# A change to a kernel

A Trainium2 kernel in raw Bass. Each change is traced through the code before it is run; then its result is given, and at the end why.

## The inputs

From the reference program:

~~~python
D_MODEL = 1024
BATCH = 1
SEQ = 256
DEPTH = 2
DEC_BATCH = 8
DEC_SEQ = 8
PAST_LEN = 2048
PAGE_SIZE = 128
D_RNN = D_MODEL
N_RNN_HEADS = 16
RNN_BLOCK = D_RNN // N_RNN_HEADS
RG_CONV_W = 4
RG_C = 8.0
D_CONV = D_MODEL
CC_CONV_W = 31
D_FF = 2816
N_EXPERTS = 8
TOP_K = 2
D_FF_EXPERT = 1408
N_DENSE = (DEPTH + 1) // 2
N_MOE = DEPTH // 2
D_IN = 2 * D_RNN + 2 * D_CONV + 2 * D_MODEL
EPS = 1e-6
kernel_name = "hybrid_rglru_conformer_adaln_moe_step"
_drawn_inputs = setup_inputs
def setup_inputs(seed: int = 0) -> dict:
    key = jax.random.key(seed)
    ks = iter(jax.random.split(key, 48))
    nrm = lambda shape, s: jax.random.normal(next(ks), shape, jnp.float32) * s
    D = D_MODEL
    u = jax.random.uniform(next(ks), (DEPTH, D_RNN), jnp.float32, 0.9, 0.999)
    a0 = u ** (1.0 / RG_C)
    rg_lambda = jnp.log(a0) - jnp.log1p(-a0)
    return {
        "x_prompt": nrm((BATCH, SEQ, D), 1.0),
        "x_sample": nrm((DEC_BATCH, DEC_SEQ, D), 1.0),
        "c_prompt": nrm((BATCH, D), 1.0),
        "c_sample": nrm((DEC_BATCH, D), 1.0),
        "state_rglru_h": nrm((DEPTH, DEC_BATCH, D_RNN), 0.5),
        "state_rglru_conv": nrm((DEPTH, DEC_BATCH, RG_CONV_W - 1, D_RNN), 1.0),
        "state_cconv": nrm((DEPTH, DEC_BATCH, CC_CONV_W - 1, D_CONV), 0.5),
        "ada_w": nrm((DEPTH, D, 6 * D), 0.5 * D ** -0.5),
        "ada_b": nrm((DEPTH, 6 * D), 0.02),
        "norm1_g": 1.0 + nrm((DEPTH, D), 0.02),
        "norm2_g": 1.0 + nrm((DEPTH, D), 0.02),
        "w_in": nrm((DEPTH, D, D_IN), D ** -0.5),
        "rg_conv_w": nrm((DEPTH, RG_CONV_W, D_RNN), RG_CONV_W ** -0.5),
        "rg_conv_b": nrm((DEPTH, D_RNN), 0.02),
        "rg_wa": nrm((DEPTH, N_RNN_HEADS, RNN_BLOCK, RNN_BLOCK), RNN_BLOCK ** -0.5),
        "rg_ba": nrm((DEPTH, D_RNN), 0.02),
        "rg_wx": nrm((DEPTH, N_RNN_HEADS, RNN_BLOCK, RNN_BLOCK), RNN_BLOCK ** -0.5),
        "rg_bx": nrm((DEPTH, D_RNN), 0.02),
        "rg_lambda": rg_lambda,
        "w_branch_a": nrm((DEPTH, D_RNN, D), D_RNN ** -0.5),
        "cc_dw_w": nrm((DEPTH, CC_CONV_W, D_CONV), CC_CONV_W ** -0.5),
        "cc_dw_b": nrm((DEPTH, D_CONV), 0.02),
        "cc_ln_g": 1.0 + nrm((DEPTH, D_CONV), 0.02),
        "cc_ln_b": nrm((DEPTH, D_CONV), 0.02),
        "w_branch_b": nrm((DEPTH, D_CONV, D), D_CONV ** -0.5),
        "b_branch_b": nrm((DEPTH, D), 0.02),
        "w_out": nrm((DEPTH, D, D), D ** -0.5),
        "ffn_w_gate": nrm((N_DENSE, D, D_FF), D ** -0.5),
        "ffn_w_up": nrm((N_DENSE, D, D_FF), D ** -0.5),
        "ffn_w_down": nrm((N_DENSE, D_FF, D), D_FF ** -0.5),
        "moe_router_w": nrm((N_MOE, D, N_EXPERTS), D ** -0.5),
        "moe_router_b": nrm((N_MOE, N_EXPERTS), 0.01),
        "moe_w_gate": nrm((N_MOE, N_EXPERTS, D, D_FF_EXPERT), D ** -0.5),
        "moe_w_up": nrm((N_MOE, N_EXPERTS, D, D_FF_EXPERT), D ** -0.5),
        "moe_w_down": nrm((N_MOE, N_EXPERTS, D_FF_EXPERT, D), D_FF_EXPERT ** -0.5),
        "final_norm_g": 1.0 + nrm((D,), 0.02),
    }
def setup_inputs(seed=0):
    import zlib
    import numpy as np
    out = dict(_drawn_inputs(seed))
    spreads = {}
    factors = {'rg_ba': 8.0, 'rg_bx': 3.862, 'final_norm_g': 2.953}
    for name, (base, spread) in spreads.items():
        noise = np.random.default_rng([zlib.crc32(name.encode()), seed]).standard_normal(out[name].shape)
        drawn = base * np.exp(spread * noise) if base else spread * noise
        out[name] = __import__('jax').numpy.asarray(drawn.astype(out[name].dtype))
    for name, factor in factors.items():
        out[name] = (out[name] * factor).astype(out[name].dtype)
    return out
~~~

## The kernel

This version passes the check below. Parts that the changes do not touch are left out, as marked.

~~~python
from contextlib import ExitStack
import concourse.bass as bass
from concourse import mybir
F32 = mybir.dt.float32
F32R = mybir.dt.float32r
BF16 = mybir.dt.bfloat16
I32 = mybir.dt.int32
ALU = mybir.AluOpType
ACT = mybir.ActivationFunctionType
AX = mybir.AxisListType
P = 128
DEPTH = 2
D = 1024
NT = D // P
TP = 256
NB, TS = 8, 8
T = TP + NB * TS
NSEQ = 1 + NB
KR, KC = 4, 31
PR, PC = KR - 1, KC - 1
XR_W = PR + TP + NB * (PR + TS)
U_W = PC + TP + NB * (PC + TS)
NF = 2816 // P
# ... lines 24 to 28 left out
RING = 4
PER_LAYER = 48 + 8 + 8 + 8
DENSE = 3 * NF
C_LAYER = (0, PER_LAYER + DENSE)
NCHUNK = 2 * PER_LAYER + DENSE
NSLICE = 12
MCH = 8 * 352
MRAW, MSPL = 4, 3
# ... lines 37 to 42 stand in the diff
_n = 0
for _l in range(DEPTH):
    for _name, _w in (("n1g", NT), ("n2g", NT), ("rgw", KR * NT), ("rgb", NT), ("ba", NT), ("bx", NT),
                      ("lam", NT), ("ccw", KC * NT), ("ccb", NT), ("lng", NT), ("lnb", NT), ("bbb", NT),
                      ("adab", 48), ("h0", NT * NB)):
# ... lines 48 to 60 left out
def build(nc, stream, ada, moe, cols_d, cst_d, wrg_d, x_d, rc_d, cc_d, y_o, h_o, rc_o, cc_o):
    with ExitStack() as ctx:
        def sem(name):
            return ctx.enter_context(nc.semaphore(name))
        at = [16512]
        def place(name, shape, dt, offset=None):
            size = 2 if dt == BF16 else 4
            for n in shape[1:]:
                size *= n
            if offset is None:
                offset = at[0]
                at[0] += (size + 31) // 32 * 32
            return nc.alloc_sbuf_tensor_at(name, shape, dt, offset=offset)
# ... lines 74 to 81 left out
        mod = [place(f"mod{l}", [P, 48, NSEQ], F32) for l in range(DEPTH)]
        modrow = place("modrow", [P, 512], F32)
# ... lines 84 to 89 stand in the diff
        ebi = place("ebi", [P, NBLK], I32)
        o_xn = at[0]
# ... lines 92 to 94 left out
        tmp = place("tmp", [P, RING, T], F32)
# ... lines 96 to 100 left out
        o_arena = at[0]
        gy = place("gy", [P, NT, T], F32)
        sga = place("sga", [P, NT, T], F32)
        upad = place("upad", [P, NT, U_W], F32)
        o_xr = at[0]
        xrp = place("xrp", [P, NT, XR_W], F32)
        th = place("th", [P, NT, T], F32, o_xr)
        o_xc = at[0]
        xc = place("xc", [P, NT, T], F32)
        sgb = place("sgb", [P, NT, T], F32, o_xc)
        o_a = at[0]
# ... lines 112 to 114 left out
        bb = place("bb", [P, NT, T], F32)
        q_lo = place("q_lo", [P, NT, T], F32R, o_b)
        o_v = at[0]
        v = place("v", [P, NT, T], F32)
        assert o_v + 18432 <= 229344, o_v
# ... lines 120 to 126 stand in the diff
        mhi = place("mhi", [P, MSPL, MCH], F32R, o_arena)
        mlo = place("mlo", [P, MSPL, MCH], F32R, o_arena + MSPL * MCH * 4)
        assert o_arena + 2 * MSPL * MCH * 4 <= o_b
        hn_tok = place("hn_tok", [P, 3, 3, D], BF16, o_v)
# ... lines 131 to 153 left out
        def cv(name, l, w):
            n = _COL[name, l] if l is not None else _COL[name]
            return cols[:, n:n + w]
# ... lines 157 to 161 left out
        rc_in = sem("rc_in")
        raw_landed = [sem(f"raw_landed{i}") for i in range(RING)]
        hi_ready = sem("hi_ready")
        lo_ready = sem("lo_ready")
# ... lines 166 to 172 stand in the diff
        mod_copied = sem("mod_copied")
        mod_ready = sem("mod_ready")
        csil_ready = sem("csil_ready")
        pad_ready = sem("pad_ready")
# ... lines 177 to 182 left out
        norm_ready = sem("norm_ready")
        rg_done = sem("rg_done")
        rg_sig = sem("rg_sig")
        rg_exp = sem("rg_exp")
        rg_sq = sem("rg_sq")
# ... lines 188 to 193 stand in the diff
        m_ready = sem("m_ready")
        dve_c = sem("dve_c")
# ... lines 196 to 234 left out
        def samples(ap):
            return ap[:, TP:T].rearrange("p (b t) -> p b t", b=NB)
        def samples8(buf):
            return buf[:, :, TP:T].rearrange("p i (b t) -> p i b t", b=NB)
        def bc_t(ap):
            return ap.unsqueeze(2).broadcast_to([P, NB, TS])
        def stages(l):
            c = C_LAYER[l]
            return dict(gg=c, xr=c + 16, yr=c + 24, ga=c + 32, ba=c + 40, gb=c + 48, bb=c + 56, wo=c + 64,
                        gu=c + 72, dn=c + 72 + 2 * NF)
# ... lines 245 to 251 stand in the diff
        R_REL, R_M = 560, 560 + 3 * NBLK * NE
        block = ctx.enter_context(nc.Block())
        @block.sync
        def _(e):
# ... lines 256 to 267 stand in the diff
            for c in range(RING):
                chunk(c, c)
            e.dma_start(wrg[:], wrg_d[0]).then_inc(wrg_in, 16)
            def run(c0, n):
                k, r = n // 4, n % 4
                if k:
                    with e.Fori(0, k) as g:
                        for j in range(4):
                            e.wait_ge(lo_ready, g * 4 + (c0 + j - RING + 1))
                            chunk(c0 + j, g * 4 + (c0 + j))
                for j in range(4 * k, n):
                    e.wait_ge(lo_ready, c0 + j - RING + 1)
                    chunk(c0 + j, c0 + j)
            def states(l):
                for i in range(NT):
                    for buf, h, src in ((xrp, PR, rc_d), (upad, PC, cc_d)):
# ... lines 284 to 292 stand in the diff
                e.wait_ge(st_ready, 2 * l + 2)
                e.dma_start(h_o[l], hlast[:]).then_inc(out_done, 16)
                e.wait_ge(tmp_used, T_BASE[l] + 16)
                e.dma_start(cc_o[l, :, :, 0, :], upad[:, :, TP:TP + PC]).then_inc(out_done, 16)
                for i in range(NT):
                    e.dma_start(cc_o[l, :, i, 1:NSEQ, :], upad[:, i, PC + TP:].rearrange(
                        "p (b t) -> p b t", b=NB)[:, :, TS:TS + PC]).then_inc(out_done, 16)
# ... lines 300 to 303 left out
            e.dma_start(adas[1][0][:], ada[NSLICE]).then_inc(ada_landed[0], 16)
# ... lines 305 to 307 left out
            e.wait_ge(norm_ready, 2 * NT)
            e.dma_start(adas[1][1][:], ada[NSLICE + 1]).then_inc(ada_landed[1], 16)
            with e.Fori(0, 5) as g:
                for h in range(2):
                    for j in range(4):
                        c = st0["gu"] + 4 + 4 * h + j
                        e.wait_ge(lo_ready, g * 8 + (c - RING + 1))
                        chunk(c, g * 8 + c)
                    e.wait_ge(ada_rows, g * 2 + (NSLICE + h + 1))
                    e.dma_start(adas[1][h][:], ada[g * 2 + (NSLICE + h + 2)]).then_inc(ada_landed[h], 16)
            run(st0["dn"], NF)
            run(st1["gg"], 4)
            e.wait_ge(chunk_done, st1["gg"])
# ... lines 321 to 324 left out
            e.wait_ge(chunk_done, NCHUNK)
# ... lines 326 to 340 left out
            for i in range(NT):
                e.wait_ge(y_out, i + 1)
                e.dma_start(y_o[:, i, :], bb[:, i, :]).then_inc(out_done, 16)
            e.wait_ge(out_done, DEPTH * STORES + 16 * NT)
        @block.gpsimd
        def _(e):
# ... lines 347 to 349 left out
            def low(c_static, c):
                s = c_static % RING
                e.wait_ge(hi_ready, c + 1)
                e.tensor_tensor(wlo[:, s, :], raw[:, s, :], whi[:, s, :].bitcast(F32), ALU.subtract
                                ).then_inc(lo_ready, 1)
            def run(c0, n):
                k = n // 4
                with e.Fori(0, k) as g:
                    for j in range(4):
                        low(c0 + j, g * 4 + (c0 + j))
                for c in range(c0 + 4 * k, c0 + n):
                    low(c, c)
            def pads():
                e.memset(upad[:, :, 0:PC], 0.0).then_inc(pad_ready, 1)
# ... lines 364 to 376 stand in the diff
                e.tensor_tensor(mlo[:, s % MSPL, MDVE:], mraw[:, s % MRAW, MDVE:],
                                mhi[:, s % MSPL, MDVE:].bitcast(F32), ALU.subtract).then_inc(m_lo_pool, 1)
            for q in range(MSPL):
                mlow(0, q)
            for t, m in enumerate(TT):
# ... lines 382 to 393 left out
        def _(e):
            def split_mm(out, w, x2, start, stop):
                e.matmul(out, w[0], x2[0], start=start, stop=False)
                e.matmul(out, w[0], x2[1], start=False, stop=False)
# ... lines 398 to 404 stand in the diff
                    if c_static - E_OFF[l] >= RING:
                        e.wait_ge(evac_done, c - (E_OFF[l] + 3))
                    for k in range(NT):
                        if ready is not None:
                            e.wait_ge(*ready(k))
                        mm = split_mm(ps[s][:, 0:T], wtile(s, k), (xs[0][:, k, :], xs[1][:, k, :]),
                                      k == 0, k == NT - 1)
                    mm.then_inc(chunk_done, 1)
                if ready is not None or n < 4:
                    for c in range(c0, c0 + min(n, 4)):
                        one(c, c, ready if c == c0 else None)
                    c0, n = c0 + 4, n - 4
                if n > 0:
# ... lines 418 to 423 stand in the diff
                for k in range(NT):
                    q = 32 * (k % 4)
                    mm = e.matmul(ps[5][q:q + 32, :], csil[:, k, :], mk[:, k, :], start=k < 4, stop=k >= 4)
                mm.then_inc(ada_rows, 1)
            def turn(s):
                e.wait_ge(row_copied, s + 2)
                e.wait_ge(mod_copied, s + 1)
                for j in range(4):
                    mm = e.matmul(ps[6][:, NSEQ * j:NSEQ * (j + 1)], modrow[:, j * P:(j + 1) * P],
                                  ct("sel", NSEQ), start=True, stop=True)
                mm.then_inc(ada_turned, 1)
            def stat(buf, waits):
                for i in range(NT):
                    if i in waits:
                        e.wait_ge(*waits[i])
                    mm = e.matmul(ps[4][:, 0:T], ones[:], buf[:, i, :], start=i == 0, stop=i == NT - 1)
                mm.then_inc(stat_done, 1)
            def norm(n):
                stat(ab, {i: (sq_ready, NT * n + i + 1) for i in range(NT)})
            e.sem_inc(ada_turned, 1)
# ... lines 444 to 458 stand in the diff
                        e.wait_ge(conv_step, CONVS * l + 2 * (2 * 2 * KC) + 2 * 2 * KR * (i // 2 + 1))
                    for w in range(2):
# ... lines 461 to 463 left out
                        e.matmul(ps[4 + n % 4][:, 0:T], wrg[:, w, i, :], xc[:, i, :], start=True, stop=True
                                 ).then_inc(rg_done, 1)
                main(l, st["ga"], 8, xs)
# ... lines 467 to 472 stand in the diff
                main(l, st["gb"] + 6, 2, xs)
                main(l, st["bb"], 8, (q_hi, q_lo), lambda k: (v_ready, NT * l + k + 1))
# ... lines 475 to 483 stand in the diff
                            s = cs % RING
                            e.wait_ge(lo_ready, c + 1)
                            e.wait_ge(evac_done, c - 3)
                            for k in range(NT):
                                if first and j == 0:
                                    e.wait_ge(norm_ready, NT + k + 1)
# ... lines 490 to 503 stand in the diff
                        s = cs % RING
                        e.wait_ge(lo_ready, k + (st["dn"] + 1))
                        e.wait_ge(tmp_used, k * 2 + (T_GU + 2))
# ... lines 507 to 519 left out
            e.wait_ge(norm_ready, 3 * NT + 1)
# ... lines 521 to 616 left out
        def _(e):
            links = [0]
            def link(ins):
                links[0] += 1
                ins.then_inc(act_c, 1)
                e.wait_ge(act_c, links[0])
            def high(c_static, c):
                s = c_static % RING
                e.wait_ge(raw_landed[s], (c - c_static) * 4 + 16 * (c_static // RING + 1))
# ... lines 626 to 632 stand in the diff
                        e.wait_ge(tmp_used, c - c0_first + (t0 - RING + 1))
                    evac(c_static - c0_first, c - c0_first, ps[c_static % RING][:, 0:T]).then_inc(evac_done, 1)
                    if splits:
                        high(c_static + RING, c + RING)
                c0_first = c0
                if t0 == 0 or not splits or n < 4:
                    for c in range(c0, c0 + min(n, 4)):
                        one(c, c)
                    c0, n = c0 + 4, n - 4
                if n > 0:
# ... lines 643 to 648 stand in the diff
                e.wait_ge(ada_rows, s + 1)
                e.wait_ge(ada_turned, s + 1)
                e.activation(modrow[:], ps[5][:], ACT.Copy).then_inc(row_copied, 1)
            def mod_copy(l, s):
                e.wait_ge(ada_turned, s + 2)
                e.activation(mod[l][:, bass.ds((s - NSLICE * l) * 4, 4), :].rearrange("p a b -> p (a b)"),
                             ps[6][:, 0:4 * NSEQ], ACT.Copy).then_inc(mod_copied, 1)
            def square(n, i):
                if n == 4:
                    e.wait_ge(x_final, 1)
# ... lines 659 to 670 stand in the diff
                        e.activation(bb[:, i, :], bb[:, i, :], ACT.Copy, scale=col("fg", None, i)
                                     ).then_inc(y_out, 1)
                    return
                for i in range(NT):
                    e.wait_ge(xs_ready, NT * n + i + 1)
                    e.activation(bb[:, i, 0:TP], bb[:, i, 0:TP], ACT.Identity,
                                 scale=mod[l][:, 24 * k + 8 + i, 0:1], bias=mod[l][:, 24 * k + i, 0:1]
                                 ).then_inc(hn_ready, 1)
            e.sem_inc(row_copied, 1)
            e.sem_inc(mod_copied, 1)
            e.wait_ge(x_in, 48)
            e.wait_ge(const_ready, 3)
            e.activation(csil[:, :, 0:NSEQ], cv("c", None, NT * NSEQ).rearrange("p (k b) -> p k b", b=NSEQ),
                         ACT.Silu).then_inc(csil_ready, 1)
            for l in range(DEPTH):
# ... lines 686 to 692 stand in the diff
                high(c, c)
            for l in range(DEPTH):
# ... lines 695 to 703 stand in the diff
                    return e.activation(sa_of(xrp, i, PR), samples(p), ACT.Copy)
                def sa_of(buf, i, hist):
# ... lines 706 to 713 stand in the diff
                        e.wait_ge(rg_done, 2 * NT * l + n + 1)
                        e.activation(buf[:, i, :], ps[4 + n % 4][:, 0:T], ACT.Sigmoid, bias=col(b, l, i)
# ... lines 716 to 731 left out
                e.activation(mean[:], ps[4][:, 0:T], ACT.Copy, scale=1.0 / D).then_inc(ln_act, 1)
# ... lines 733 to 737 left out
                e.activation(std[:], ps[4][:, 0:T], ACT.Sqrt, bias=eps[:], scale=1.0 / D).then_inc(std_ready, 1)
# ... lines 739 to 745 left out
                ev_tmp = lambda j, i, p: e.activation(tmp[:, j % RING, :], p, ACT.Copy)
                stage(l, st["wo"], 4, ev_tmp, t0=tb + 24)
                for j in range(4):
                    stage(l, st["wo"] + 4 + j, 1, lambda _, i, p: ev_tmp(j, i, p), t0=tb + 28 + j, splits=l == 0)
                    square(2 * l + 1, j)
# ... lines 751 to 773 stand in the diff
                    for c in range(st["dn"] + 20 + 4, st["dn"] + NF + 4):
                        high(c, c)
                    e.wait_ge(chunk_done, st["dn"] + NF)
                    for m in range(NT):
                        e.wait_ge(tmp_used, T_GU + 2 * NF + m - 3)
                        e.activation(tmp[:, m % RING, :], ps[m][:, 0:T], ACT.Copy).then_inc(evac_done, 1)
            def mhigh(b, q):
# ... lines 781 to 784 left out
                e.activation(mhi[:, s % MSPL, :], mraw[:, s % MRAW, :], ACT.Copy).then_inc(m_hi, 1)
# ... lines 786 to 794 left out
            for t, m in enumerate(TT):
                e.wait_ge(hn_rest, 2 * t + 2)
                e.activation(hn_tok[0:m, 1, t, :], rest[0:m, t, :], ACT.Copy).then_inc(hn_part, 1)
# ... lines 798 to 806 left out
            def expert(b, more):
                for q in range(MPER):
# ... lines 809 to 814 left out
                    if q == 8:
                        e.wait_ge(wt_done, b + 1)
                        e.wait_ge(sc_done, b * NT + 1)
                        e.activation(wct[:], ps[5][:, 0:T], ACT.Copy).then_inc(wct_ready, 1)
                        for n, (bank, w) in enumerate(((4, 512), (0, 512), (1, 384))):
                            e.wait_ge(ht_done, b * 3 + (n + 1))
                            e.activation(hT_hi[:, 4 * n:4 * n + w // P, :].rearrange("p a s -> p (a s)"),
                                         ps[bank][:, 0:w], ACT.Copy).then_inc(hT_hi_ready, 1)
                        if more:
                            gathered(b + 1)
                    if q >= 8:
                        j = q - 8
                        e.wait_ge(m_done, b * MPER + (q + 1))
                        e.activation(yblk[:, j * DW:(j + 1) * DW], ps[(2 + j) % 4][:, 0:DW],
                                     ACT.Copy).then_inc(y_ready, 1)
# ... lines 830 to 836 left out
        def _(e):
            links = [0]
            def link(ins):
                links[0] += 1
                ins.then_inc(dve_c, 1)
                e.wait_ge(dve_c, links[0])
            def low(n, out, hi, src):
                return e.tensor_tensor(out, src, hi.bitcast(F32), ALU.subtract)
# ... lines 845 to 848 left out
            def norm(n, split):
                l, k = n // 2, n % 2
                e.wait_ge(std_ready, (1, 3, 4, 6, 7)[n])
                link(e.reciprocal(rstd[:], std[:]))
                if n == 4:
                    for i in range(NT):
                        e.tensor_tensor(bb[:, i, :], x[:, i, :], rstd[:], ALU.mult).then_inc(xs_ready, 1)
                    return
# ... lines 857 to 862 stand in the diff
                                     ALU.add))
                if not split:
                    e.sem_inc(norm_ready, 1)
                else:
                    for i in range(NT):
                        e.wait_ge(hn_ready, NT * n + i + 1)
# ... lines 869 to 901 stand in the diff
                link(e.tensor_tensor(samples(src), samples(src), bc_t(mod[l][:, k + i, 1:]), ALU.mult))
                e.tensor_tensor(samples(x[:, i, :]), samples(x[:, i, :]), samples(src), ALU.add
# ... lines 904 to 923 left out
            flat = lambda buf: buf[:].rearrange("p i t -> p (i t)")
# ... lines 925 to 931 stand in the diff
                def make_u(i):
                    e.wait_ge(evac_done, st["gg"] - eo + 2 * i + 2)
                    s = 2 * i % RING
                    pr, sa = seg(upad, i, PC, PC)
                    e.tensor_tensor(pr, tmp[:, s, 0:TP], tmp[:, s + 1, 0:TP], ALU.mult)
                    e.tensor_tensor(sa, samples(tmp[:, s, :]), samples(tmp[:, s + 1, :]), ALU.mult
                                    ).then_inc(tmp_used, 2)
                make_u(0)
                make_u(1)
# ... lines 941 to 952 stand in the diff
                e.tensor_copy(rclast[:, :, 1:, :], xrp[:, :, PR + TP:].rearrange(
                    "p i (b t) -> p i b t", b=NB)[:, :, :, TS:TS + PR]).then_inc(st_ready, 1)
                e.wait_ge(tmp_used, tb + 16)
                def decay():
# ... lines 957 to 961 left out
                def recur():
                    e.wait_ge(rg_root, l + 1)
                    link(e.tensor_tensor(flat(bb), flat(bb), flat(th), ALU.mult))
                    first = lambda buf: samples8(buf)[:, :, :, 0]
# ... lines 966 to 969 left out
                    e.memset(first(ab), 0.0).then_inc(dve_c, 1)
# ... lines 971 to 975 left out
                    e.tensor_copy(hlast[:, :, 1:], samples8(xc)[:, :, :, TS - 1]).then_inc(st_ready, 1)
                    e.wait_ge(evac_done, st["yr"] - eo + NT)
                    for h in range(2):
                        half = lambda buf: buf[:, 4 * h:4 * h + 4, :].rearrange("p i t -> p (i t)")
# ... lines 980 to 987 stand in the diff
                link(e.reciprocal(rstd[:], std[:]))
                for i in range(NT):
                    e.tensor_tensor(v[:, i, :], v[:, i, :], rstd[:], ALU.mult).then_inc(ln_cent, 1)
                for i in range(NT):
                    e.wait_ge(ln_act, 10 * l + 2 + i + 1)
                    link(e.tensor_copy(q_hi[:, i, :], v[:, i, :]))
                    low(1, q_lo[:, i, :], q_hi[:, i, :], v[:, i, :]).then_inc(v_ready, 1)
                link(e.tensor_tensor(flat(gy), flat(gy), flat(sga), ALU.mult))
                for i in range(NT):
                    e.wait_ge(evac_done, st["bb"] - eo + i + 1)
                    tm = tmp[:, i % RING, :]
                    link(e.tensor_tensor(tm, tm, sgb[:, i, :], ALU.mult))
                    e.tensor_tensor(sgb[:, i, :], tm, gy[:, i, :], ALU.add).then_inc(tmp_used, 1)
                    e.wait_ge(tmp_used, tb + 16 + i + 1)
                    link(e.tensor_copy(xn_hi[:, i, :], sgb[:, i, :]))
                    low(1, xn_lo[:, i, :], xn_hi[:, i, :], sgb[:, i, :]).then_inc(m_ready, 1)
                for i in range(NT):
                    e.wait_ge(evac_done, st["wo"] - eo + i + 1)
                    residual(l, 16, i, tmp[:, i % RING, :], tmp_used)
                norm(2 * l + 1, l == 0)
                if l == 0:
                    for f in range(NF):
                        e.wait_ge(evac_done, st["gu"] + 2 * f + 2)
# ... lines 1011 to 1014 left out
                        low(1, h_lo[:, f, :], h_hi[:, f, :], hf).then_inc(tmp_used, 2)
                    for i in range(NT):
                        e.wait_ge(evac_done, st["dn"] + i + 1)
                        residual(l, 40, i, tmp[:, i % RING, :], tmp_used)
            R = lambda off, n: route[:, off:off + n]
# ... lines 1020 to 1079 left out
            slot = R(R_C, 24)
# ... lines 1081 to 1167 left out
def kernel(**a):
# ... lines 1169 to 1172 left out
    def tiles(w):
        k, m = w.shape
        return w.reshape(k // P, P, m // P, P).transpose(2, 1, 0, 3).reshape(m // P, P, k)
    def slices(w, n):
# ... lines 1177 to 1181 left out
    parts = []
# ... lines 1183 to 1191 left out
    ada = np.concatenate([slices(a["ada_w"][l], 512) for l in range(DEPTH)]).reshape(DEPTH * NSLICE, P, NT, 512)
# ... lines 1193 to 1240 left out
~~~

## The check

Each version is built for the chip and then run in the instruction-level simulator with its race detector on. The run must end, and the outputs must be finite and agree with the reference within bounds. A version can fail by a data race, a semaphore race, a deadlock, NaN or inf, wrong values, a read of memory that it has not written, or a refusal by the build. The simulator fills memory that was never written with NaN and refuses most reads of bytes that still belong to an earlier tile.

## Change 1, to the kernel above

~~~diff
--- before.py
+++ after.py
@@ -37,6 +37,7 @@
 MPER = 12
 GW, DW = FE // 4, D // 4
 NBLK = 12
+NV = 5
 MDVE = 5 * MCH // 8
 TT = (128, 128, 64)
 _COL = {}
@@ -84,6 +85,7 @@
         std = place("std", [P, T], F32)
         rstd = place("rstd", [P, T], F32)
         mean = place("mean", [P, T], F32)
+        prod = place("prod", [P, (NT - NV) * NB * TS], F32)
         hlast = place("hlast", [P, NT, NSEQ], F32)
         rclast = place("rclast", [P, NT, NSEQ, PR], F32)
         nbi = place("nbi", [P, 2], I32)
@@ -120,7 +122,10 @@
         h_hi = place("h_hi", [P, NF, T], F32R, o_arena)
         h_lo = place("h_lo", [P, NF, T], F32R, o_arena + NF * T * 4)
         assert o_arena + 2 * NF * T * 4 <= o_a
-        adas = [[place(f"ada0_{i}", [P, NT, 512], F32, o_arena + 16384 * i) for i in range(4)],
+        NA = 4
+        assert NA * 512 == 2 * D and o_arena + 49152 <= o_a
+        adas = [[place(f"ada0_{i}", [P, NT, 512], F32, o) for i, o in enumerate(
+                    (o_arena, o_arena + 16384, o_arena + 32768, o_v, o_a))],
                 [place("ada1_0", [P, NT, 512], F32, o_v), place("ada1_1", [P, NT, 512], F32, o_a)]]
         mraw = place("mraw", [P, MRAW, MCH], F32, o_ring)
         assert MRAW * MCH * 4 <= o_arena - o_ring
@@ -166,7 +171,7 @@
         chunk_done = sem("chunk_done")
         evac_done = sem("evac_done")
         tmp_used = sem("tmp_used")
-        ada_landed = [sem(f"ada_landed{i}") for i in range(4)]
+        ada_landed = [sem(f"ada_landed{i}") for i in range(5)]
         ada_rows = sem("ada_rows")
         row_copied = sem("row_copied")
         ada_turned = sem("ada_turned")
@@ -188,6 +193,7 @@
         rg_root = sem("rg_root")
         q_ready = sem("q_ready")
         conv_step = sem("conv_step")
+        pool_step = sem("pool_step")
         ln_cent = sem("ln_cent")
         ln_act = sem("ln_act")
         v_ready = sem("v_ready")
@@ -245,7 +251,7 @@
         E_OFF = (0, NF - NT)
         T_BASE = (0, 16 + 8 + 8 + 2 * NF + NT)
         T_GU = 32
-        CONVS = 2 * NT * (KR + KC)
+        CONVS = 2 * NT * KR + (NT + NV) * KC
         STORES = 16 * (3 + NT)
         R_SEL, R_P, R_T, R_W, R_C, R_N, R_BASE = 0, 24, 48, 64, 88, 112, 144
         R_A, R_B = 160, 352
@@ -256,12 +262,8 @@
             e.dma_start(cols[:], cols_d).then_inc(x_in, 16)
             e.dma_start(cst[:], cst_d).then_inc(x_in, 16)
             e.dma_start(x[:], x_d).then_inc(x_in, 16)
-            for s in range(4):
+            for s in range(NA):
                 e.dma_start(adas[0][s][:], ada[s]).then_inc(ada_landed[s], 16)
-            with e.Fori(0, NSLICE // 4 - 1) as g:
-                for s in range(4):
-                    e.wait_ge(ada_rows, g * 4 + s + 1)
-                    e.dma_start(adas[0][s][:], ada[g * 4 + s + 4]).then_inc(ada_landed[s], 16)
             def chunk(c_static, c):
                 s = c_static % RING
                 e.dma_start(raw[:, s, :], stream[c]).then_inc(raw_landed[s], 16)
@@ -284,9 +286,19 @@
                         e.dma_start(buf[:, i, h + TP:].rearrange("p (b t) -> p b t", b=NB)[:, :, 0:h],
                                     src[l, :, i]).then_inc(rc_in, 16)
             st0, st1 = stages(0), stages(1)
-            e.wait_ge(ada_rows, NSLICE)
+            e.wait_ge(ada_rows, NA)
             states(0)
-            run(RING, st0["bb"] - RING)
+            e.wait_ge(norm_ready, NT)
+            e.dma_start(adas[0][NA][:], ada[NA]).then_inc(ada_landed[NA], 16)
+            run(RING, 4)
+            with e.Fori(0, NSLICE - NA - 1) as g:
+                e.wait_ge(ada_rows, g + (NA + 1))
+                e.dma_start(adas[0][NA][:], ada[g + (NA + 1)]).then_inc(ada_landed[NA], 16)
+                for j in range(4):
+                    e.wait_ge(lo_ready, g * 4 + (8 + j - RING + 1))
+                    chunk(j, g * 4 + (8 + j))
+            c_next = 8 + 4 * (NSLICE - NA - 1)
+            run(c_next, st0["bb"] - c_next)
             def store_states(l):
                 e.wait_ge(st_ready, 2 * l + 1)
                 e.dma_start(rc_o[l], rclast[:]).then_inc(out_done, 16)
@@ -364,13 +376,43 @@
                 e.memset(xrp[:, :, 0:PR], 0.0).then_inc(pad_ready, 1)
             for c in range(4):
                 low(c, c)
-            e.wait_ge(ada_rows, NSLICE)
+            e.wait_ge(ada_rows, NA)
             pads()
+            def conv_tap(l, k):
+                rows_of = lambda buf, h, o: buf[:, NV:, h + TP:].rearrange("p i (b t) -> p i b t", b=NB)[:, :, :, o:o + TS]
+                src, out = rows_of(upad, PC, k), rows_of(v, 0, 0)
+                vec = lambda name, k: cv(name, l, (k + 1) * NT)[:, k * NT + NV:(k + 1) * NT].unsqueeze(2).unsqueeze(
+                    3).broadcast_to([P, NT - NV, NB, TS])
+                n = pool_n[0]
+                if k == 0:
+                    e.tensor_tensor(out, src, vec("ccw", 0), ALU.mult).then_inc(pool_step, 1)
+                    e.wait_ge(pool_step, n + 1)
+                    e.tensor_tensor(out, out, vec("ccb", 0), ALU.add).then_inc(pool_step, 1)
+                else:
+                    e.wait_ge(pool_step, n)
+                    prod4 = prod[:].rearrange("p (i b t) -> p i b t", b=NB, t=TS)
+                    e.tensor_tensor(prod4, src, vec("ccw", k), ALU.mult).then_inc(pool_step, 1)
+                    e.wait_ge(pool_step, n + 1)
+                    e.tensor_tensor(out, out, prod4, ALU.add).then_inc(pool_step, 1)
+                pool_n[0] += 2
+            pool_n = [0]
+            def mixer(l):
+                st = stages(l)
+                run(st["gg"] + 4, 16)
+                e.wait_ge(rc_in, 16 * 2 * NT * (l + 1))
+                e.wait_ge(pad_ready, 2 * (l + 1))
+                e.wait_ge(tmp_used, T_BASE[l] + 16)
+                for k in range(KC):
+                    low(st["gg"] + 20 + k, st["gg"] + 20 + k)
+                    conv_tap(l, k)
+                low(st["gg"] + 20 + KC, st["gg"] + 20 + KC)
+            mixer(0)
             g1 = stages(1)["gg"]
-            run(4, g1)
+            run(20 + KC + 1, g1 + 4 - (20 + KC + 1))
             e.wait_ge(chunk_done, g1)
             pads()
-            run(g1 + 4, NCHUNK - g1 - 4)
+            mixer(1)
+            run(g1 + 20 + KC + 1, NCHUNK - (g1 + 20 + KC + 1))
             def mlow(b, q):
                 s = q % MPER
                 e.wait_ge(m_hi, b * MPER + (q + 1))
@@ -398,7 +440,7 @@
                 return e.matmul(out, w[1], x2[0], start=False, stop=stop)
             def wtile(s, u):
                 return whi[:, s, u * P:(u + 1) * P], wlo[:, s, u * P:(u + 1) * P]
-            def main(l, c0, n, xs, ready=None):
+            def main(l, c0, n, xs, ready=None, slices=None):
                 def one(c_static, c, ready=None):
                     s = c_static % RING
                     e.wait_ge(lo_ready, c + 1)
@@ -418,6 +460,10 @@
                     with e.Fori(0, n // 4) as g:
                         for j in range(4):
                             one(c0 + j, g * 4 + (c0 + j))
+                            if slices is not None and j == 1:
+                                turn(g + slices)
+                        if slices is not None:
+                            rows(NA, g + (slices + 1), g * 16 + 32, adas[0][NA])
             def rows(slot, s, n_landed, mk):
                 e.wait_ge(ada_landed[slot], n_landed)
                 e.wait_ge(row_copied, s + 1)
@@ -444,15 +490,23 @@
             e.sem_inc(sc_done, 1)
             e.wait_ge(x_in, 48)
             e.wait_ge(csil_ready, 1)
-            with e.Fori(0, NSLICE // 4) as g:
-                for slot in range(4):
-                    rows(slot, g * 4 + slot, g * 16 + 16, adas[0][slot])
-                    turn(g * 4 + slot)
+            norm(0)
+            for slot in range(NA):
+                rows(slot, slot, 16, adas[0][slot])
+                turn(slot)
             for l in range(DEPTH):
                 st = stages(l)
-                norm(2 * l)
+                if l:
+                    norm(2 * l)
                 xs = (xn_hi, xn_lo)
-                main(l, st["gg"], 32, xs, lambda k: (norm_ready, NT * 2 * l + k + 1))
+                main(l, st["gg"], 4, xs, lambda k: (norm_ready, NT * 2 * l + k + 1))
+                if l == 0:
+                    rows(NA, NA, 16, adas[0][NA])
+                    main(l, st["gg"] + 4, 28, xs, None, NA)
+                    turn(NSLICE - 1)
+                    e.wait_ge(mod_copied, NSLICE + 1)
+                else:
+                    main(l, st["gg"] + 4, 28, xs)
                 e.wait_ge(wrg_in, 16 * (l + 1))
                 for i in range(NT):
                     if i % 2 == 0:
@@ -467,6 +521,7 @@
                 main(l, st["ba"], 8, (q_hi, q_lo), lambda k: (q_ready, 2 * l + k // 4 + 1))
                 main(l, st["gb"], 2, xs)
                 e.wait_ge(conv_step, CONVS * (l + 1))
+                e.wait_ge(pool_step, 2 * KC * (l + 1))
                 stat(v, {})
                 main(l, st["gb"] + 2, 4, xs)
                 stat(th, {0: (ln_act, 10 * l + 2)})
@@ -475,9 +530,8 @@
                 main(l, st["wo"], 8, xs, lambda k: (m_ready, NT * l + k + 1))
                 norm(2 * l + 1)
                 if l == 0:
-                    rows(0, NSLICE, 16 * 4, adas[1][0])
-                    turn(NSLICE)
-                    def four(g8, h, first):
+                    rows(0, NSLICE, 16 * 2, adas[1][0])
+                    def four(g8, h, first, s):
                         for j in range(4):
                             cs = st["gu"] + 4 * h + j
                             c = g8 + cs
@@ -490,14 +544,15 @@
                                 mm = split_mm(ps[s][:, 0:T], wtile(s, k), (xn_hi[:, k, :], xn_lo[:, k, :]),
                                               k == 0, k == NT - 1)
                             mm.then_inc(chunk_done, 1)
-                    four(0, 0, True)
-                    rows(1, NSLICE + 1, 16 * 4, adas[1][1])
-                    turn(NSLICE + 1)
+                            if j == 1:
+                                turn(s)
+                    four(0, 0, True, NSLICE)
+                    rows(1, NSLICE + 1, 16 * 2, adas[1][1])
                     with e.Fori(0, 5) as g:
                         for h in range(2):
-                            four(g * 8 + 4, h, False)
-                            rows(h, g * 2 + (NSLICE + 2 + h), g * 16 + 16 * 5, adas[1][h])
-                            turn(g * 2 + (NSLICE + 2 + h))
+                            four(g * 8 + 4, h, False, g * 2 + (NSLICE + 1 + h))
+                            rows(h, g * 2 + (NSLICE + 2 + h), g * 16 + 16 * 3, adas[1][h])
+                    turn(2 * NSLICE - 1)
                     e.wait_ge(evac_done, st["dn"])
                     e.wait_ge(mod_copied, 2 * NSLICE + 1)
                     def down(cs, k, start, stop):
@@ -626,7 +681,7 @@
                 if c_static >= RING:
                     e.wait_ge(chunk_done, c - (RING - 1))
                 e.activation(whi[:, s, :], raw[:, s, :], ACT.Copy).then_inc(hi_ready, 1)
-            def stage(l, c0, n, evac, t0=None, splits=True):
+            def stage(l, c0, n, evac, t0=None, splits=True, slices=None):
                 def one(c_static, c):
                     e.wait_ge(chunk_done, c + 1)
                     if t0 is not None and c_static - c0_first + t0 >= RING:
@@ -643,6 +698,10 @@
                     with e.Fori(0, n // 4) as g:
                         for j in range(4):
                             one(c0 + j, g * 4 + (c0 + j))
+                            if slices is not None and j == 1:
+                                mod_copy(0, g + slices)
+                        if slices is not None:
+                            ada_copy(g + (slices + 1))
             def tile(buf, i):
                 return buf[:, bass.ds(i, 1), :].rearrange("p a t -> p (a t)")
             def ada_copy(s):
@@ -659,12 +718,17 @@
                 elif n:
                     e.wait_ge(tmp_used, (0, T_GU, T_BASE[1], T_BASE[1] + T_GU)[n] - (NT - 1 - i))
                 e.activation(ab[:, i, :], x[:, i, :], ACT.Square).then_inc(sq_ready, 1)
-            def norm(n, i0=0):
-                l, k = n // 2, n % 2
+            def norm_std(n, i0=0):
                 for i in range(i0, NT):
                     square(n, i)
                 e.wait_ge(stat_done, (0, 3, 4, 7, 8)[n] + 1)
                 e.activation(std[:], ps[4][:, 0:T], ACT.Sqrt, bias=eps[:], scale=1.0 / D).then_inc(std_ready, 1)
+            def norm(n, i0=0):
+                l, k = n // 2, n % 2
+                if n:
+                    norm_std(n, i0)
+                else:
+                    e.wait_ge(mod_ready, 1)
                 if n == 4:
                     for i in range(NT):
                         e.wait_ge(xs_ready, NT * n + i + 1)
@@ -686,7 +750,8 @@
                 link(e.activation(small[:, 0, l, :], cv("lam", l, NT), ACT.Abs))
             for l in range(DEPTH):
                 e.activation(small[:, 1, l, :], small[:, 0, l, :], ACT.Exp, scale=-1.0).then_inc(csil_ready, 1)
-            with e.Fori(0, NSLICE) as s:
+            norm_std(0)
+            for s in range(NA):
                 ada_copy(s)
                 mod_copy(0, s)
             for c in range(RING):
@@ -695,9 +760,12 @@
                 st = stages(l)
                 tb = T_BASE[l]
                 norm(2 * l)
-                stage(l, st["gg"], 16,
-                      lambda j, i, p: e.activation(tmp[:, j % RING, :], p, ACT.Sigmoid if j % 2 == 0 else ACT.Copy),
-                      t0=tb)
+                ev_gg = lambda j, i, p: e.activation(tmp[:, j % RING, :], p, ACT.Sigmoid if j % 2 == 0 else ACT.Copy)
+                stage(l, st["gg"], 4, ev_gg, t0=tb)
+                if l == 0:
+                    ada_copy(NA)
+                first = lambda n: NA + n if l == 0 else None
+                stage(l, st["gg"] + 4, 12, ev_gg, t0=tb + 4, slices=first(0))
                 def evac_xr(j, i, p):
                     e.activation(xrp[:, bass.ds(i, 1), PR:PR + TP].rearrange("p a t -> p (a t)"), p[:, 0:TP],
                                  ACT.Copy)
@@ -706,8 +774,11 @@
                     w = hist + TS
                     row = buf[:, bass.ds(i, 1), hist + TP:hist + TP + NB * w].rearrange("p a w -> p (a w)")
                     return row.rearrange("p (b t) -> p b t", b=NB)[:, :, hist:hist + TS]
-                stage(l, st["xr"], 8, evac_xr)
-                stage(l, st["yr"], 8, lambda j, i, p: e.activation(tile(gy, i), p, ACT.Gelu_apprx_tanh))
+                stage(l, st["xr"], 8, evac_xr, slices=first(3))
+                stage(l, st["yr"], 8, lambda j, i, p: e.activation(tile(gy, i), p, ACT.Gelu_apprx_tanh),
+                      slices=first(5))
+                if l == 0:
+                    mod_copy(0, NSLICE - 1)
                 for i in range(NT):
                     for w, (buf, b) in enumerate(((ab, "ba"), (bb, "bx"))):
                         n = 2 * i + w
@@ -751,23 +822,23 @@
                 norm(2 * l + 1, 4)
                 if l == 0:
                     ada_copy(NSLICE)
-                    mod_copy(1, NSLICE)
                     gu = lambda j, i, p: e.activation(tmp[:, j % RING, :], p, ACT.Silu if j % 2 == 0 else ACT.Copy)
-                    def four(g8, c0):
+                    def four(g8, c0, s):
                         for j in range(4):
                             c = g8 + (c0 + j)
                             e.wait_ge(chunk_done, c + 1)
                             e.wait_ge(tmp_used, c + (T_GU - st["gu"] - RING + 1))
                             gu(j, None, ps[(c0 + j) % RING][:, 0:T]).then_inc(evac_done, 1)
                             high(c0 + j + RING, c + RING)
-                    four(0, st["gu"])
+                            if j == 1:
+                                mod_copy(1, s)
+                    four(0, st["gu"], NSLICE)
                     ada_copy(NSLICE + 1)
-                    mod_copy(1, NSLICE + 1)
                     with e.Fori(0, 5) as g:
                         for h in range(2):
-                            four(g * 8, st["gu"] + 4 + 4 * h)
+                            four(g * 8, st["gu"] + 4 + 4 * h, g * 2 + (NSLICE + 1 + h))
                             ada_copy(g * 2 + (NSLICE + 2 + h))
-                            mod_copy(1, g * 2 + (NSLICE + 2 + h))
+                    mod_copy(1, 2 * NSLICE - 1)
                     with e.Fori(0, NF // 4) as g:
                         for j in range(4):
                             high(st["dn"] + 4 + j, g * 4 + (st["dn"] + 4 + j))
@@ -857,6 +928,8 @@
                 for i in range(NT):
                     e.tensor_tensor(bb[:, i, 0:TP], x[:, i, 0:TP], rstd[:, 0:TP], ALU.mult).then_inc(xs_ready, 1)
                 link(e.tensor_tensor(bb[:, :, TP:T], x[:, :, TP:T], bc_tiles(rstd[:, TP:T], T - TP), ALU.mult))
+                if n == 0:
+                    finish_mod(0, 0, 2 * NT)
                 link(e.tensor_tensor(samples8(bb), samples8(bb), bc_seq(mod[l][:, 24 * k + 8:24 * k + 16, 1:]),
                                      ALU.mult))
                 link(e.tensor_tensor(samples8(bb), samples8(bb), bc_seq(mod[l][:, 24 * k:24 * k + 8, 1:]),
@@ -869,33 +942,40 @@
                         link(e.tensor_copy(xn_hi[:, i, :], bb[:, i, :]))
                         low(1, xn_lo[:, i, :], xn_hi[:, i, :], bb[:, i, :]).then_inc(norm_ready, 1)
             conv_n = [0]
-            def conv(l, K, pair, srcs, dst, w, b, between=None):
+            def conv(l, K, tiles, srcs, dst, w, b, between=None):
+                sums = 2 * len(tiles) - (sum(i >= NV for i in tiles) if K == KC else 0)
                 for k in range(K):
                     if between and k in between:
                         between[k]()
-                    for t in range(2):
-                        i = 2 * pair + t
+                    for i in tiles:
                         pr, sa = seg(srcs, i, K - 1, k)
-                        for src, out in ((pr, dst[:, i, 0:TP]), (sa, samples(dst[:, i, :]))):
+                        parts = [(pr, dst[:, i, 0:TP]), (sa, samples(dst[:, i, :]))]
+                        if K == KC and i >= NV:
+                            parts.pop()
+                        for src, out in parts:
                             if k == 0:
                                 ins = e.tensor_scalar(out, src, col(w, l, i), col(b, l, i), ALU.mult, ALU.add)
                             else:
-                                e.wait_ge(conv_step, conv_n[0] - 3)
+                                e.wait_ge(conv_step, conv_n[0] - (sums - 1))
                                 ins = e.scalar_tensor_tensor(out=out, in0=src, scalar=col(w, l, k * NT + i),
                                                              in1=out, op0=ALU.mult, op1=ALU.add)
                             ins.then_inc(conv_step, 1)
                             conv_n[0] += 1
-            def finish_mod(l):
-                e.wait_ge(mod_copied, NSLICE * (l + 1) + 1)
+            def finish_mod(l, a, b):
+                e.wait_ge(mod_copied, NSLICE * l + b // 4 + 1)
                 m = mod[l]
-                link(e.tensor_tensor(m[:], m[:], cv("adab", l, 48).unsqueeze(2).broadcast_to([P, 48, NSEQ]), ALU.add))
+                link(e.tensor_tensor(m[:, a:b, :], m[:, a:b, :], cv("adab", l, 48)[:, a:b].unsqueeze(2).broadcast_to(
+                    [P, b - a, NSEQ]), ALU.add))
                 for k, g in ((8, "n1g"), (32, "n2g")):
-                    e.scalar_tensor_tensor(out=m[:, k:k + 8, :], in0=m[:, k:k + 8, :], scalar=1.0,
-                                           in1=cv(g, l, NT).unsqueeze(2).broadcast_to([P, NT, NSEQ]),
-                                           op0=ALU.add, op1=ALU.mult).then_inc(mod_ready, 1)
+                    if a <= k < b:
+                        e.scalar_tensor_tensor(out=m[:, k:k + 8, :], in0=m[:, k:k + 8, :], scalar=1.0,
+                                               in1=cv(g, l, NT).unsqueeze(2).broadcast_to([P, NT, NSEQ]),
+                                               op0=ALU.add, op1=ALU.mult).then_inc(mod_ready, 1)
                 for k in (16, 40):
-                    e.tensor_scalar(m[:, k:k + 8, :], m[:, k:k + 8, :], 1.0, None, ALU.add).then_inc(mod_ready, 1)
-                e.wait_ge(mod_ready, 4 * (l + 1))
+                    if a <= k < b:
+                        e.tensor_scalar(m[:, k:k + 8, :], m[:, k:k + 8, :], 1.0, None, ALU.add
+                                        ).then_inc(mod_ready, 1)
+                e.wait_ge(mod_ready, 4 * l + (1 if b <= 16 else 4))
             def residual(l, k, i, src, last):
                 e.scalar_tensor_tensor(out=x[:, i, 0:TP], in0=src[:, 0:TP], scalar=mod[l][:, k + i, 0:1],
                                        in1=x[:, i, 0:TP], op0=ALU.mult, op1=ALU.add)
@@ -925,7 +1005,8 @@
             for l in range(DEPTH):
                 st = stages(l)
                 tb, eo = T_BASE[l], E_OFF[l]
-                finish_mod(l)
+                if l:
+                    finish_mod(l, 0, 48)
                 norm(2 * l, True)
                 if l == 0:
                     e.wait_ge(pad_ready, 2)
@@ -941,12 +1022,12 @@
                 e.wait_ge(rc_in, 16 * 2 * NT * (l + 1))
                 e.wait_ge(pad_ready, 2 * (l + 1))
                 e.wait_ge(tmp_used, tb + 4)
-                conv(l, KC, 0, upad, v, "ccw", "ccb", {7 * n: (lambda i=n + 1: make_u(i)) for n in range(1, 5)})
+                conv(l, KC, (0, 1), upad, v, "ccw", "ccb", {7 * n: (lambda i=n + 1: make_u(i)) for n in range(1, 5)})
                 e.wait_ge(tmp_used, tb + 12)
-                conv(l, KC, 1, upad, v, "ccw", "ccb", {4: lambda: make_u(6), 11: lambda: make_u(7)})
+                conv(l, KC, (2, 3), upad, v, "ccw", "ccb", {4: lambda: make_u(6), 11: lambda: make_u(7)})
                 e.wait_ge(evac_done, st["xr"] - eo + NT)
                 for pair in range(NT // 2):
-                    conv(l, KR, pair, xrp, xc, "rgw", "rgb")
+                    conv(l, KR, (2 * pair, 2 * pair + 1), xrp, xc, "rgw", "rgb")
                 if l:
                     e.wait_ge(out_done, STORES * l)
                 e.tensor_copy(rclast[:, :, 0, :], xrp[:, :, TP:TP + PR])
@@ -980,8 +1061,9 @@
                         link(e.tensor_tensor(half(gy), half(gy), half(xc), ALU.mult))
                         link(e.tensor_copy(half(q_hi), half(gy)))
                         low(1, half(q_lo), half(q_hi), half(gy)).then_inc(q_ready, 1)
-                conv(l, KC, 2, upad, v, "ccw", "ccb", {20: decay, 25: recur})
-                conv(l, KC, 3, upad, v, "ccw", "ccb")
+                conv(l, KC, (4, 5, 6, 7), upad, v, "ccw", "ccb", {10: decay, 14: recur})
+                if l == 0:
+                    finish_mod(0, 2 * NT, 48)
                 e.wait_ge(ln_act, 10 * l + 1)
                 e.tensor_tensor(v[:], v[:], bc_tiles(mean[:], T), ALU.subtract).then_inc(ln_cent, 1)
                 e.wait_ge(std_ready, 3 * l + 2)
~~~

### Trace

1. Hunks in order.
   - `NV = 5` is new, and so is `prod`, [P, 192] F32, 768 bytes.
   - `adas[0]` becomes five slots at o_arena, +16384, +32768, o_v and o_a. `ada_landed` grows to 5 and `pool_step` is new.
   - `CONVS` becomes 64 + 13·31.
   - Sync loads slices 0..3 up front, then slices 4..11 through slot 4 among the chunks.
   - Pool gets `conv_tap` and `mixer`, which write `v` and `prod`.
   - PE `main` gets `slices`, `norm(0)` moves first, and a `pool_step` wait is added. `four` gets a parameter `s` and calls `turn(s)` at j == 1 (ps[6], `modrow`).
   - ACT makes the same moves for `ada_copy` and `mod_copy`, and splits out `norm_std`.
   - DVE gets `conv` over tile tuples, and `finish_mod` over column ranges in two parts.

2. Arena bytes: gy 10240, sga 10240, upad 8·590·4 = 18880, xrp 11104 and xc 10240 give 60704. Three slots need 49152 and the assert holds. `prod` adds 768 bytes. The total up to o_v cannot be formed, because placement lines are left out.

3. Does slot 4 at o_a overwrite live data? It covers 16384 bytes from o_a, which reaches into `bb`. Sync issues `ada[NA]` after `e.wait_ge(norm_ready, NT)`. Each increment follows the `low` that reads `bb[:, i, :]`, so bb is dead by then. The next writers of `bb` are the sigmoids behind `rg_done`, and PE issues those matmuls after rows(11). MATMULs start and complete in program order per the Trainium skill's TensorE page, so slot 4 has been read. Slots 0..2 lie under gy, sga, upad and xrp, and `states(0)` and `pads()` wait for ada_rows ≥ 4.

4. First slices. `ada_copy(s)` and `mod_copy(0, s)` run for s = 0..3 and bring row_copied and mod_copied to 5. DVE `finish_mod(0, 0, 16)` waits for 0 + 4 + 1 = 5. It adds the bias with a link, scales columns 8..15, and raises mod_ready to 1. ACT `norm(0)` waits for mod_ready 1. The later call (16, 48) waits for 13 and for mod_ready 1 + 1 + 2 = 4. Layer 1 waits for 25 and 8. These agree.

5. Could the interleaved slices deadlock?
   - PE: chunks 0..3, rows(4) with landed 16, then for g = 0 chunks 4 and 5, turn(4), chunks 6 and 7, rows(5) with landed 32.
   - ACT: evacuations 0..3, `ada_copy(4)`, evacuations 4 and 5, `mod_copy(0, 4)`, evacuations 6 and 7, `ada_copy(5)`.
   - Sync: ada[5] after ada_rows ≥ 5, then chunks 8..11. ACT's high(8) needs chunk 8, and rows(4) precedes chunk 4 on PE, so there is no cycle.
   - Middle, g = 3: chunks 16..19, turn(7), rows(8), landed 80.
   - Last, g = 6: chunks 28..31, turn(10), rows(11), landed 128 = 8 loads.
   - ACT's three stages cover mod_copy 4..6, 7..8 and 9..10, then slice 11 alone. `e.wait_ge(mod_copied, NSLICE + 1)` frees ps[6] before the gates reuse it.
   - Sync sends chunks 8..35, then c_next = 36.

6. Pool chunk coverage. Lows run 0..3, 4..19, 20..50 among 31 taps, 51, then 52..141 (90 chunks, g1 = 138). Layer 1 covers 142..157, 158..188, 189 and 190..209. Each chunk is split once. The wait for tmp_used 16 needs DVE's make_u(7), which needs only chunks 0..15.

7. Tap operands: upad rows [P, 3, 8, 8] at offset k of 38-wide rows, k + 8 ≤ 38; coefficient columns k·8 + 5..k·8 + 7; `prod` 3·64. All are SBUF, which GpSimd may touch. A Pool instruction does not wait for its predecessor, but `pool_step` waits n and n + 1 order `prod` and `out` both ways. The total is 62 per layer, equal to PE's `2 * KC * (l + 1)` before `stat(v)`. The mean and DVE's subtraction follow from that. v's former slot 3 was read by rows(3) long before.

8. DVE counts. Group (4, 5, 6, 7) has 8 − 3 = 5 operations per tap, and waiting for conv_n − 4 covers the operation five back. The total is 13·31 + 64, matching CONVS. The rg wait of 248 + 16·(pair + 1) still matches the two full pairs.

9. Layer-0 FFN landed counts: slot sem 0 has one early load plus ada[12], so 32 is right. In the loop 16·3 at g = 0 and 112 at g = 4 are also right.

10. Which value does `turn(s)` receive in PE's `four(g8, h, first, s)`? The call is `four(0, 0, True, NSLICE)`, so s enters as 12. The loop body then runs `s = cs % RING`, the printed line before `e.wait_ge(lo_ready, c + 1)`, and uses it in `ps[s]` and `wtile(s, k)`. With st["gu"] = 72 and j == 1, cs = 73 and s = 1. With h = 1, cs = 77 and s is again 1. Every `turn(s)` in `four` is therefore `turn(1)`.

11. `turn(1)` waits for row_copied ≥ 3 and mod_copied ≥ 2. Both have been at 13 since layer 0's mixer, so they order nothing. The intended turn(12) needed row_copied ≥ 14, which is ACT's `ada_copy(12)` writing `modrow` from ps[5].

12. Does another wait supply that order? PE's chunk 72 waits for norm_ready, which descends from ACT's `hn_ready` inside norm(1); `ada_copy(NSLICE)` comes after that norm. Chunk 73 waits for evac_done ≥ 70, whose increments all precede it. The splits of chunks 72..75 were made during the `wo` stages, also before it. So PE's read of `modrow` at the first turn has no edge from the ACT write. ACT's write waits for ada_rows 13 and ada_turned 13, both already met.

13. Later trips. rows(13) waits for row_copied 14, so it is ordered. The turn after chunk 77 waits through evac_done ≥ 74 and lo_ready ≥ 78. Both come from ACT work up to chunk 73, while `ada_copy(13)` follows chunk 75's evacuation. That read is unordered too. The ps[6] rewrite no longer waits for the previous mod_copy either. The last `turn(2 * NSLICE - 1)` stands outside `four` and keeps its proper index.

14. Nothing hangs, since turns still increment ada_turned once each, in the same number. ACT's `four` never reassigns its `s`, so the fault is on PE alone. Wrong modulation for layer 1 is possible but depends on timing; the missing order exists on every schedule. The layer-0 mixer, which runs earlier, showed no fault. The forecast is a data race on `modrow` between ACT's copy and PE's turn, with ps[6] next.

Verdict before the run: it fails with a data race (chance of passing: 4 in 100).

### Result

The version failed with a data race.

~~~text
RaceCondition: Single-core race (core 0)
READ(modrow_59) without proper synchronization with prior op WRITE(modrow_59) which is Activation instruction #264, but this READ is only synchronized with Activation instructions through #263.
Prior Instruction I-6959 : ACT Activation wait:S[ada_turned]>=13 out=[dt.float32@modrow_59_set:[[512, 128], [1, 512]]] in=[dt.float32@ps5_set:[[512, 128], [1, 512]], 0, 1, 0] func=ActivationFunctionType.Copy  update:S[row_copied]++1
Current Instruction I-3017 :  PE Matmult wait:S[mod_copied]>=2 out=[dt.float32@ps6_set:[[512, 128], [1, 9]]] in=[dt.float32@cst_51_set+384:[[477, 128], [1, 9]], dt.float32@modrow_59_set:[[512, 128], [1, 128]]] start_tensor_calc=True stop_tensor_calc=True tile_size=(128, 128) tile_position=(0, 0) 
~~~

## Trying a fix

Steps 10 to 12 found this. PE's READ of `modrow` carries `S[mod_copied]>=2`, the wait of `turn(1)`; ACT's WRITE #264 carries `S[ada_turned]>=13`, that of `ada_copy(12)`. The slice number needs its own name in PE's `four`; ACT's `four` never rebinds `s`.

~~~diff
--- before.py
+++ after.py
@@ -532,5 +532,5 @@
                 if l == 0:
                     rows(0, NSLICE, 16 * 2, adas[1][0])
-                    def four(g8, h, first, s):
+                    def four(g8, h, first, turned):
                         for j in range(4):
                             cs = st["gu"] + 4 * h + j
@@ -546,5 +546,5 @@
                             mm.then_inc(chunk_done, 1)
                             if j == 1:
-                                turn(s)
+                                turn(turned)
                     four(0, 0, True, NSLICE)
                     rows(1, NSLICE + 1, 16 * 2, adas[1][1])
~~~

The first turn now waits for row_copied 14 and mod_copied 13, and the loop's turns for the copies of their own slices. ACT's `ada_copy(12)` needs only ada_rows 13 and ada_turned 13, already met, and each later copy needs only an earlier turn, so no cycle forms. The counts end at row_copied 25 and mod_copied 25. What remains is a fault in layer 1's mixer or the second layer's modulation that this race hid; its counts agree. Chance of passing: 90 in 100.

The patched version passed the check.

The run confirms that the renamed parameter removes the reported race and that no other fault shows in the simulator; the patched version was not run on a chip. It cures the fault and gives up no part of the change. The forecast's "each later copy needs only an earlier turn" is false: `ada_copy(s)` also waits for `ada_rows`, so `ada_copy(13)` needs `rows(1, NSLICE + 1, ...)` too. PE issues those rows before the loop, and each later `rows` in the loop ahead of the turn that waits for its copy, so still no cycle forms.

## Why change 1 failed

Engines are ordered only by semaphores (the Trainium skill, the architecture overview), and a wait on a count reached long before does not order the waiting engine after a later write. Before the change `turn(NSLICE)` and its fellows stood outside `four`, where no bank index could reach their argument. A chip could be harmed: PE may read old `modrow` rows and produce wrong layer-1 modulation.

The trace in hindsight. The forecast was right. Step 10 decided it: "Every `turn(s)` in `four` is therefore `turn(1)`". Steps 11 and 12 gave the thresholds and the missing edge, and they hold. Step 2 left the total up to o_v open because placements are left out; the result shows that the build accepted it. Step 3 rested partly on the left-out placement at o_a, and the patched version keeps that slot unchanged. Step 13 also named the `ps[6]` rewrite before the previous `mod_copy`. That was not run on its own; the same rename closes it, since `turn` then waits for the right `mod_copied`.

To carry over. When a change adds a parameter to a helper and uses it after existing lines, check whether the body already assigns that name. Then evaluate the semaphore thresholds with the value that actually arrives.
